# A change to a kernel

A Trainium2 kernel in raw Bass. Each change is traced through the code before it is run; then its result is given, and at the end why.

## The inputs

From the reference program:

~~~python
D_MODEL = 1024
BATCH = 1
SEQ = 256
DEPTH = 2
MEM_LEN = 256
EPS = 1e-6
N_EVEN = (DEPTH + 1) // 2
N_ODD = DEPTH // 2
MLSTM_HEADS = 4
MLSTM_DQK = 64
MLSTM_DV = 128
MLSTM_CHUNK = 64
GATE_SOFTCAP = 15.0
SB_HEADS = 4
SB_DH = 128
SB_BLOCK = 128
GDN_HEADS = 8
GDN_DK = 128
GDN_DV = 128
GDN_CONV = 4
GDN_CHUNK = 64
XA_HEADS = 4
XA_DH = D_MODEL // XA_HEADS
D_FF = 4 * D_MODEL
ML_QK = MLSTM_HEADS * MLSTM_DQK
ML_V = MLSTM_HEADS * MLSTM_DV
SB_W = SB_HEADS * SB_DH
AB_SIZES = (ML_QK, ML_QK, ML_V, ML_V, MLSTM_HEADS, MLSTM_HEADS, SB_W, SB_W, SB_W)
AB_IN = sum(AB_SIZES)
AB_OUT = ML_V + SB_W
GDN_QK = GDN_HEADS * GDN_DK
GDN_VW = GDN_HEADS * GDN_DV
GDN_CONV_CH = 2 * GDN_QK + GDN_VW
C_SIZES = (GDN_CONV_CH, GDN_VW, GDN_HEADS, GDN_HEADS)
C_IN = sum(C_SIZES)
HEAD_DIM = 64
ROPE_DIM = HEAD_DIM // 4
ROPE_THETA = 500000.0
N_FOX_HEADS = 8
N_DSA_HEADS = 8
N_MOBA_HEADS = D_MODEL // HEAD_DIM
DSA_KV_RANK = 128
DSA_NOPE_DIM = HEAD_DIM - ROPE_DIM
DSA_V_DIM = HEAD_DIM
def setup_inputs(seed=0):
    out = dict(first_inputs(seed))
    for name, value in second_inputs(seed + 1).items():
        if name != "x":
            out[name + "_2"] = value
    return out
def setup_inputs(seed=0):
    import zlib
    import numpy as np
    out = dict(_drawn_inputs(seed))
    spreads = {}
    factors = {'ab_b_i': 8.0,
     'ab_head_gain': 5.139,
     'c_head_gain': 6.787,
     'xa_norm': 8.0,
     'mem_norm': 8.0,
     'attn_norm_2': 5.035,
     'ffn_norm_2': 4.976,
     'final_norm_2': 2.839,
     'g_ckv_2': 8.0,
     'conv_b_2': 8.0}
    for name, (base, spread) in spreads.items():
        noise = np.random.default_rng([zlib.crc32(name.encode()), seed]).standard_normal(out[name].shape)
        drawn = base * np.exp(spread * noise) if base else spread * noise
        out[name] = jnp.asarray(drawn.astype(out[name].dtype))
    for name, factor in factors.items():
        out[name] = (out[name] * factor).astype(out[name].dtype)
    return out
~~~

## The kernel

This version passes the check below. Parts that the changes do not touch are left out, as marked.

~~~python
from contextlib import ExitStack
import numpy as np
import concourse.bass as bass
from concourse import mybir
F32 = mybir.dt.float32
F32R = mybir.dt.float32r
I32 = mybir.dt.int32
ACT = mybir.ActivationFunctionType
ALU = mybir.AluOpType
AX = mybir.AxisListType.X
P = 128
T = 256
TT = T // P
D = 1024
C = D // P
EPS = 1e-6
# ... lines 17 to 22 left out
BANKS = 4
ML_H, SB_H, GD_H, XA_H, FOX_H, DSA_H, IDX_H, MOBA_H = 4, 4, 8, 4, 8, 8, 4, 16
FF = 4096
FF2 = 2816
FF2_C = FF2 // P
TOPK = 64
# ... lines 29 to 52 left out
    at = 0
# ... lines 54 to 63 left out
    at = 0
# ... lines 65 to 73 left out
class Counts:
    def __init__(self, eng, sems):
        self.eng, self.sems, self.seen = eng, sems, {}
    def expect(self, name, n=1):
        self.seen[name] = self.seen.get(name, 0) + n
        return self.seen[name]
    def more(self, name, n=1):
        self.eng.wait_ge(self.sems(name), self.expect(name, n))
def build_program(nc, panels, consts_in, smalls_in, x_in, mem_in, pos_in, out):
    with ExitStack() as ctx:
        def sb(name, shape, dt=F32):
            return ctx.enter_context(nc.sbuf_tensor(name, shape, dt))
        sems = {}
        def sem(name):
            if name not in sems:
                sems[name] = ctx.enter_context(nc.semaphore(name))
            return sems[name]
        def sb_over(name, over, shape, dt, over_dt):
            with nc.sbuf_tensor(over, shape, over_dt) as other:
                pass
            return sb(name, shape, dt), other
        ring_hi = sb("ring_hi", [P, RING, PANEL * P], F32R)
        ring, ring_lo = sb_over("ring", "ring_lo", [P, RING, PANEL * P], F32, F32R)
        consts = sb("consts", [P, N_CONST])
        smalls = sb("smalls", [P, N_SMALL])
        xT = sb("xT", [P, C, T])
        x_hi = sb("x_hi", [P, C, T], F32R)
        x_lo = sb("x_lo", [P, C, T], F32R)
        memn = sb("memn", [P, C, T])
        sq = sb("sq", [P, C, T])
        scratch, mix_hi = sb_over("scratch", "mix_hi", [P, C, T], F32, F32R)
        mixT, mix_lo = sb_over("mixT", "mix_lo", [P, C, T], F32, F32R)
        WORK = 17208
        work, work_r = sb_over("work", "work_parts", [P, WORK], F32, F32R)
        rstd = sb("rstd", [P, 2, 2 * T])
# ... lines 109 to 114 stand in the diff
        def const(name, rows=P):
            at, n = CONSTS[name]
            return consts[0:rows, at:at + n]
        def small(name, rows=P):
            at, n = SMALLS[name]
            return smalls[0:rows, at:at + n]
        ident, tri, rot = const("ident"), const("tri"), const("rot")
        ones = const("ones")[:, 0:P]
        eps = const("eps")
# ... lines 124 to 132 left out
        def pair(ap):
            return ap.rearrange("p (a b) -> p a b", b=T)
# ... lines 135 to 177 left out
        ev = area(0, 17, T)
        EV_IQ, EV_IK, EV_KR, EV_CKV, EV_DQ, EV_FQ, EV_FK = 0, 2, 3, 4, 5, 9, 13
        fv, dv = (area(4352 + 1040 * i, 2 * 8, 65) for i in range(2))
        dk = area(6432, 4, T)
# ... lines 182 to 188 left out
        iw = area(13056, 2, 4)
        top8 = area(13064, 2, 8)
        rope_tmp = sq[:, 2:4, :]
        mo_q, mo_k, mo_v = area(0, 8, T), area(2048, 8, T), area(4096, 2 * 16, 65)
        mo_diag, mo_norm = area(6176, P), area(6176 + P, TT)
# ... lines 194 to 210 left out
        def _(sp):
            first = CONSTS["ident"][0]
            sp.dma_start(xT[:, :, :], x_in).then_inc(sem("stream_here"), 16)
# ... lines 214 to 220 left out
            sp.dma_start(memn[:, :, :], mem_in).then_inc(sem("memory_here"), 16)
# ... lines 222 to 229 left out
            sp.wait_ge(sem("renewed"), 2 * C)
            sp.dma_start(out, xT[:, :, :]).then_inc(sem("stored"), 16)
            sp.wait_ge(sem("stored"), 16)
        @block.gpsimd
        def _(pool):
# ... lines 235 to 248 left out
        norm_banks = []
        @block.tensor
        def _(pe):
            told = Counts(pe, sem)
            state = {"head": 0, "block": 0, "used": 0, "act": 0, "dve": 0}
            owner = {"act": [], "dve": []}
            def bank(who, freed_by):
                n = state[who]
                state[who] += 1
                if freed_by == "norm_used":
                    norm_banks.append(n)
                if n >= BANKS:
                    name, value = owner[who][n - BANKS]
                    pe.wait_ge(sem(name), value)
                owner[who].append((freed_by, told.expect(freed_by)))
                return (ps_act if who == "act" else ps_dve)[:, n % BANKS, :]
            def mm(o, lhsT, rhs, start, stop, full=None):
                ins = pe.matmul(o, lhsT, rhs, start=start, stop=stop, skip_group_check=True)
                mark(ins, full)
# ... lines 268 to 278 left out
            def project(who, freed_by, src, k_chunks, m_tiles, need=None, skip=(), then=None, after=None):
                for m0 in range(0, m_tiles, 2):
                    o = bank(who, freed_by)
                    for m in range(m0, m0 + 2):
                        half, k = o[:, (m - m0) * T:(m - m0 + 1) * T], 0
                        while k < k_chunks:
                            n, b0 = divmod(state["block"], PANEL)
                            s, blocks = n % RING, min(PANEL - b0, k_chunks - k)
                            state["block"] += blocks
                            if m in skip:
                                pe.wait_ge(sem("lo_made"), 2 * n + 2)
                                state["used"] += 1
                                k += blocks
                                continue
                            arriving = need and m == 0
                            if b0 == 0 and not arriving:
                                pe.wait_ge(sem("hi_made"), n + 1)
                            for i in range(2):
                                for b in range(b0, b0 + blocks):
                                    kk, cols = k + b - b0, slice(b * P, (b + 1) * P)
                                    last = kk == k_chunks - 1
                                    if i == 0:
                                        if arriving:
                                            need(kk)
                                            low_ready(n, b)
                                        mm(half, ring_hi[:, s, cols], src[0][:, kk, :], kk == 0, False)
                                        mm(half, ring_hi[:, s, cols], src[1][:, kk, :], False, False)
                                    if i == 1 and not arriving:
                                        low_ready(n, b)
                                    if i == (0 if arriving else 1):
                                        state["used"] += b == PANEL - 1
                                        full = last and (m == m0 + 1 or m + 1 in skip)
                                        mm(half, ring_lo[:, s, cols], src[0][:, kk, :], False, last,
                                           who if full else None)
                            k += blocks
                    if then and m0 == 0:
                        then()
                    if after:
                        after(m0 // 2)
# ... lines 318 to 337 left out
            def narrow(o, w, src, lo, hi, who=None):
                for k in range(C):
                    mm(o, w[:, k, lo:hi], src[:, k, :], k == 0, k == C - 1, who if k == C - 1 else None)
            def norm_sums(added=0):
                o = bank("act", "norm_used")
                chunks = ([0, 1] if added else []) + list(range(2 * added, C))
                for k in chunks:
                    if k == 0 and added:
                        told.more("squares_added")
                    elif k % 2 == 0:
                        told.more("squared")
                    mm(o[:, 0:T], ones, sq[:, k, :], k == 0, k == chunks[-1], "act" if k == chunks[-1] else None)
            def pairs_of(name):
                def need(k):
                    if k % 2 == 0:
                        told.more(name)
                return need
            x_parts, mix_parts = (x_hi, x_lo), (mix_hi, mix_lo)
# ... lines 356 to 371 left out
                        pe.wait_ge(sem("act_out"), at[h])
# ... lines 373 to 381 left out
            def attend(name, pairs, keys, values, bias=None):
                at = {}
                feats = told.seen.get("mix_lo", 0)
                for s in range(pairs + 4):
# ... lines 386 to 406 left out
                        pe.wait_ge(sem("act_out"), at[p])
# ... lines 408 to 415 left out
                    if s >= 4:
                        p = s - 4
                        pe.wait_ge(sem("head_scaled"), told.seen["head_scaled"] - min(1, pairs + 3 - s))
# ... lines 419 to 423 left out
            def out_project_chunks(feats):
                project("dve", "resid", mix_parts, C, 8, need=lambda k: pe.wait_ge(sem("mix_lo"), feats + k + 1))
# ... lines 426 to 428 left out
            def xa():
                project("dve", "xa_q", x_parts, C, 8, need=pairs_of("stream_parts"),
                        then=lambda: norm_sums(added=4))
                pe.wait_ge(sem("xa_q"), told.seen["xa_q"])
# ... lines 433 to 442 left out
            def mlp(l):
                hidden_from[f"w1_{l}"] = state["dve"] % BANKS
                project("dve", "hidden", x_parts, C, FF // P, need=pairs_of("stream_parts"),
                        then=lambda: norm_sums(added=4))
                at = told.seen["hidden"] - FF // P // 2
                project("dve", "resid", (h_hi, h_lo), FF // P, C,
                        need=lambda k: pe.wait_ge(sem("hidden"), at + k // 2 + 1) if k % 2 == 0 else None)
            def ffn(l):
                hidden_from[f"up{l}"] = state["dve"] % BANKS
                project("dve", "ff_hidden", x_parts, C, 2 * FF2_C, need=pairs_of("stream_parts"),
                        then=lambda: norm_sums(added=4))
                at = told.seen["ff_hidden"] - FF2_C
                project("dve", "resid", (f_hi, f_lo), FF2_C, C,
                        need=lambda k: pe.wait_ge(sem("ff_hidden"), at + k + 1))
# ... lines 457 to 507 left out
            pe.wait_ge(sem("act_out"), sb_at)
# ... lines 509 to 520 left out
            pe.wait_ge(sem("act_out"), told.seen["act_out"])
# ... lines 522 to 538 left out
            project("dve", "resid", mix_parts, C, 8,
                    need=lambda k: told.more("mix_parts", 3 if k == 0 else 1) if k in (0, 2) else None)
# ... lines 541 to 573 left out
            for half in range(2):
# ... lines 575 to 626 left out
                pe.wait_ge(sem("t_ready"), told.seen["t_ready"])
                at = {}
                for hh in range(HALF):
# ... lines 630 to 632 left out
                    at[hh] = told.seen["act_out"]
                for hh in range(HALF):
                    pe.wait_ge(sem("act_out"), at[hh])
                    o = bank("act", "act_out")
                    mm(o[:, 0:P], gd_kd[:, 2 * hh, :], gd_y[:, 2 * hh, :], True, True, "act")
                    at[hh] = told.seen["act_out"]
                for hh in range(HALF):
                    pe.wait_ge(sem("act_out"), at[hh])
# ... lines 641 to 643 left out
                    at[hh] = told.seen["act_out"]
                for hh in range(HALF):
                    h = half * HALF + hh
                    pe.wait_ge(sem("act_out"), at[hh])
# ... lines 648 to 651 left out
            def delta_norms(i):
                for g in {1: (0, 1), 2: (2, 3)}.get(i, ()):
                    pe.wait_ge(sem("osq"), osq_at + 2 * g + 2)
                    mm(bank("act", "norm_used"), ones, sq[:, 2 * g:2 * g + 2, :], True, True, "act")
            osq_at = told.seen["osq"] - GD_H
            memory_side(delta_norms)
# ... lines 658 to 681 stand in the diff
            pe.wait_ge(sem("roped"), told.seen["roped"])
            for t in range(TT):
                for i in range(2):
                    o = bank("act", "idx_relu")
                    r = slice(64 * i, 64 * i + 64)
                    for g in range(2):
                        mm(o[:, g * T:(g + 1) * T], ev[r, EV_IQ + g, t * P:(t + 1) * P], ev[r, EV_IK, :], True,
                           True, "act" if g else None)
            told.more("ckv")
            w_uk, w_uv = small("w_uk_2"), small("w_uv_2")
            for g0 in range(0, 4, 2):
                o = bank("dve", "dsa_keys")
                for j in range(2):
                    mm(o[:, j * T:(j + 1) * T], w_uk[:, (g0 + j) * P:(g0 + j + 1) * P], ckv_n, True, True,
# ... lines 696 to 703 stand in the diff
            told.more("gate_rows")
            def fox_bias(h, o):
                mm(o, sel_r[:, h * P:(h + 1) * P], spread_rows(rows_r), True, False)
            told.more("values_ones", 2)
            told.more("sel_ready")
            feats = attend("fox", FOX_H // 2,
                           lambda p, r: (ev[r, EV_FQ + p, :], ev[r, EV_FK + p, :]),
                           lambda h: [fv[:, k * 8 + h, :] for k in range(2)], bias=fox_bias)
            pe.wait_ge(sem("roped"), told.seen["roped"])
            pe.wait_ge(sem("dsa_keys"), told.seen["dsa_keys"])
            attend("dsa", DSA_H // 2,
                   lambda p, r: (ev[r, EV_DQ + p, :], dk[r, p, :]),
# ... lines 716 to 718 left out
            project("dve", "moba_qk", x_parts, C, 16, need=pairs_of("stream_parts"),
                    then=lambda: norm_sums(added=4))
            for n in range(8):
                rotate((mo_q if n < 4 else mo_k)[:, 2 * (n % 4):2 * (n % 4) + 2, :], n + 1, "moba_qk")
                if n % 2:
                    project_tokens("act", "act_out", x_parts, 1)
            pe.wait_ge(sem("roped"), told.seen["roped"])
            pe.wait_ge(sem("act_out"), told.seen["act_out"])
# ... lines 727 to 733 left out
        def _(act):
            told = Counts(act, sem)
            state = {"n": 0, "norm": 0, "split": 0}
            said, last = {}, []
            def tell(ins, name):
                said[name] = said.get(name, 0) + 1
                ins.then_inc(sem(name), 1)
                last[:] = [name]
            def settle():
                if last:
                    act.wait_ge(sem(last[0]), said[last[0]])
            def step(ins):
                tell(ins, "act_step")
                settle()
            def reach(stage, i=0):
                while state["split"] <= min(FIRST[stage] + i + LEAD, N_PANELS - 1):
                    n = state["split"]
                    state["split"] += 1
                    act.wait_ge(panel_here[n % RING], 16 * (n // RING + 1))
                    tell(act.activation(ring_hi[:, n % RING, :], ring[:, n % RING, :], ACT.Copy), "hi_made")
            def take():
                n = state["n"]
                state["n"] += 1
                settle()
                act.wait_ge(sem("act_full"), n + 1)
                return ps_act[:, n % BANKS, :]
            def copy_out(dst, scale=1.0, name="act_out", cols=2 * T, func=ACT.Copy):
                src = take()[:, 0:cols]
# ... lines 762 to 773 stand in the diff
                log_exp()
                o = take()
                r = rstd[0:rows, state["norm"] % 2, 0:cols]
                state["norm"] += 1
                step(act.activation(r, o[0:rows, 0:cols], ACT.Ln, bias=eps[0:rows, :], scale=mean))
                tell(act.activation(r, r, ACT.Exp, scale=-0.5), "rstd")
            def softmax_heads(heads, drain):
                for s in range(heads + 3):
                    if s < heads:
                        told.more("smax")
                        for t in range(2):
                            ins = act.activation(probs_sb[s % 3][:, t, :], scores_sb[s % 3][:, t, :], ACT.Exp,
                                                 bias=negmax[s % 3][:, t:t + 1], accum_out=rowsum[s % 3][:, t:t + 1])
                        tell(ins, "sexp")
                    if 2 <= s < heads + 2:
                        copy_out(probs_t[(s - 2) % 2], cols=2 * T)
                    if s >= 3:
                        drain(s - 3)
            def attend(pairs, chunk):
                for s in range(pairs + 4):
                    if s < pairs:
                        told.more("pair_max")
                        b = pair_scores[s % 3]
                        for n in range(4):
                            cols = P if n % 2 == 0 else T
                            ins = act.activation(b[:, n, 0:cols], b[:, n, 0:cols], ACT.Exp,
                                                 bias=pair_max[s % 3][:, 4 + n:5 + n])
                        tell(ins, "pair_exp")
                    if 2 <= s < pairs + 2:
                        for i in range(2):
# ... lines 804 to 811 stand in the diff
                step(act.activation(dst, dst, ACT.Exp, scale=-1.0))
                return act.activation(dst, dst, ACT.Ln, bias=1.0)
            def memory_side(l, start, stop):
                for p in range(start, stop):
                    reach(f"xk{l}", 2 * p + 1)
                    copy_out(xk[:, 2 * p:2 * p + 2, :], name="mem_keys")
                if stop == 4:
                    if l:
                        told.more("mixed", 2)
                    for p in range(4):
                        reach(f"xv{l}", 2 * p + 1)
                        copy_out(xv[:, :, p * T:(p + 1) * T], name="mem_values")
            def xa(l):
                reach(f"xq{l}", 1)
                rsqrt(T, 1.0 / D)
                reach(f"xo{l}")
                softmax_heads(XA_H, lambda h: copy_out(mixT[:, 2 * h:2 * h + 2, :], name="mix_out"))
                squares(f"xo{l}", C, 4)
            def hidden_bank():
                n = state["hidden"]
                state["hidden"] += 1
                return ps_dve[:, n % BANKS, :]
            def mlp(l):
                state["hidden"] = hidden_from[f"w1_{l}"]
                reach(f"w1_{l}", 1)
                rsqrt(T, 1.0 / D)
                for m in range(0, FF // P, 2):
                    reach(f"w1_{l}", m + 1)
                    o = hidden_bank()
                    told.more("relu")
# ... lines 842 to 848 stand in the diff
                rsqrt(T, 1.0 / D)
                for m in range(FF2_C):
                    reach(f"up{l}", 2 * m + 1)
# ... lines 852 to 855 left out
                    tell(act.activation(f_hi[:, m, :], u, ACT.Copy), "ff_hi")
                squares(f"down{l}", FF2_C, 3 if l else 4)
            log_exp()
            act.wait_ge(sem("stream_here"), 16)
            for c in range(0, C, 2):
                tell(act.activation(sq[:, c:c + 2, :], xT[:, c:c + 2, :], ACT.Square), "squared")
            reach("ab_in", -1)
            rsqrt(T, 1.0 / D)
            told.more("angles")
            act.activation(sinT[:, :], angle[:, 0, :], ACT.Sin)
            tell(act.activation(cosT[:, :], angle[:, 1, :], ACT.Sin), "tables")
# ... lines 867 to 869 left out
            for p, (dst, scale) in enumerate(drains):
                reach("ab_in", 2 * p + 1)
                copy_out(dst, scale=scale)
            reach("ab_in", 13)
# ... lines 874 to 883 left out
            drains = [(ml_q, {}), (ml_k, {"scale": 64 ** -0.5})]
            drains += [(ml_v[:, :, p * T:(p + 1) * T], {}) for p in range(2)]
            drains += [(ml_gate[:, 2 * p:2 * p + 2, :], {}) for p in range(2)]
            for s in range(SB_H + 2):
# ... lines 888 to 900 left out
                if s <= SB_H:
                    reach("ab_in", 15 + 2 * s)
                    copy_out(drains[s + 1][0], **drains[s + 1][1])
# ... lines 904 to 907 left out
            for h in range(ML_H):
                told.more("ml_d")
                for j in range(2):
                    ins = act.activation(ml_w[h % 2][:, j, :], ml_d[h % 2][:, j, :], ACT.Exp,
                                         bias=ab_cols[:, 4 * j + h:4 * j + h + 1])
# ... lines 913 to 958 left out
            for half in range(2):
                for s in range(HALF + 1):
                    if s < HALF:
                        h = half * HALF + s
                        told.more("gb")
                        for c in range(2):
                            act.activation(gd_dec[h % 2][:, c, :], gd_dec[h % 2][:, c, :], ACT.Exp,
                                           bias=gd_cols[:, 4 + c, h:h + 1])
                        act.activation(gd_eg[h % 2], gd_gb[h % 2][:, 0, P:T], ACT.Exp)
                        settle()
                        tell(act.activation(gd_kc[h % 2], gd_cols[:, 0, h:h + 1], ACT.Exp, scale=-1.0,
                                       bias=gd_gb[h % 2][:, 0, P - 1:P]), "decays")
# ... lines 971 to 980 left out
                for k in range(1, LEVELS):
                    for g in range(2):
                        y = gd_y[:, 4 * g:4 * g + 4, :]
                        act.activation(even(y, k), dense(take(), k), ACT.Copy)
                        tell(act.activation(odd(y, k), dense(const("ones"), k), ACT.Copy, scale=0.0), "y_ready")
# ... lines 986 to 988 left out
                log_exp()
                for hh in range(HALF):
                    o = take()
                    act.activation(gd_y[:, 2 * hh, :], o[:, 0:P], ACT.Copy)
                    tell(act.activation(gd_y[:, 2 * hh + 1, :], o[:, P:2 * P], ACT.Copy, scale=-1.0), "act_out")
                for j in range(2):
                    for hh in range(HALF):
                        copy_out(gd_b[:, 2 * hh + j, :], cols=P)
                for hh in range(HALF):
                    h = half * HALF + hh
                    o = take()
                    act.activation(qkv4[:, 2, h, :], o[:, 0:T], ACT.Copy)
                    tell(act.activation(sq[:, h, :], o[:, 0:T], ACT.Square), "osq")
            memory_side(1, 0, 2)
            for g in range(4):
# ... lines 1004 to 1006 left out
                    told.more("mixed")
                rsqrt(2 * T, 1.0 / P)
            memory_side(1, 3, 4)
# ... lines 1010 to 1033 stand in the diff
                copy_out(ev[:, EV_DQ + 2 * p:EV_DQ + 2 * p + 2, :], scale=0.125)
            reach("even_in", 10)
            for i in range(4):
                if i >= 2:
                    told.more("idx_used")
# ... lines 1039 to 1053 stand in the diff
            attend(DSA_H // 2, 4)
            squares("even_out", C, 4)
            ffn(0)
            reach("odd_in", 1)
            rsqrt(T, 1.0 / D)
            told.more("norm_columns", TT)
            for p in range(4):
                reach("odd_in", 2 * p + 17)
                o = pair(take())
# ... lines 1063 to 1069 stand in the diff
            squares("odd_out", C, 4)
            ffn(1)
            rsqrt(T, 1.0 / D)
        @block.vector
        def _(dve):
            told = Counts(dve, sem)
            state = {"n": 0, "norm": 0}
            said, last = {}, []
            def tell(ins, name):
                said[name] = said.get(name, 0) + 1
                ins.then_inc(sem(name), 1)
                last[:] = [name]
            def settle():
                if last:
                    dve.wait_ge(sem(last[0]), said[last[0]])
            def step(ins):
                tell(ins, "dve_step")
                settle()
            def take():
                n = state["n"]
                state["n"] += 1
                settle()
                dve.wait_ge(sem("dve_full"), n + 1)
                return ps_dve[:, n % BANKS, :]
            def factors(cols, mean=1.0 / D, rows=P, keep=None):
                n = norm_banks[state["norm"]]
                f = rstd[0:rows, state["norm"] % 2, 0:cols]
                m = ps_act[0:rows, n % BANKS, 0:cols]
                state["norm"] += 1
                settle()
                told.more("rstd")
                step(dve.scalar_tensor_tensor(m, m, EPS / mean, f, ALU.add, ALU.mult))
                step(dve.scalar_tensor_tensor(m, m, -0.5 * mean, f, ALU.mult, ALU.mult))
                keep = f if keep is None else keep
                tell(dve.scalar_tensor_tensor(keep, m, 1.5, f, ALU.add, ALU.mult), "norm_used")
                settle()
# ... lines 1106 to 1111 stand in the diff
                for c in range(C):
                    tell(dve.scalar_tensor_tensor(x[:, c, :], x[:, c, :], gain[:, c:c + 1], f, ALU.mult, ALU.mult),
                         name)
            def in_parts(hi, lo, x, cs, name):
                settle()
                step(dve.tensor_copy(hi[:, cs, :], x[:, cs, :]))
                tell(dve.tensor_tensor(lo[:, cs, :], x[:, cs, :], plain(hi[:, cs, :]), ALU.subtract), name)
            def norm(gain, x_free=None):
                f = factors(T)
                def whole(c0):
                    for c in range(c0, c0 + 2):
                        ins = dve.scalar_tensor_tensor(sq[:, c, :], xT[:, c, :], gain[:, c:c + 1], f, ALU.mult,
                                                       ALU.mult)
                    tell(ins, "dve_step")
                if x_free:
                    for c in range(0, C, 2):
                        whole(c)
                    told.more(*x_free)
                for c in range(0, C, 2):
                    if not x_free:
                        whole(c)
                    in_parts(x_hi, x_lo, sq, slice(c, c + 2), "normed")
            def residual(gain=None, add=0):
# ... lines 1135 to 1196 left out
            def softmax_heads(heads, mask):
                for s in range(heads + 1):
# ... lines 1199 to 1206 left out
                    if s:
                        h = s - 1
                        told.more("sexp")
                        step(dve.reciprocal(rowsum[h % 3][:, 2:4], rowsum[h % 3][:, 0:2]))
                        for t in range(2):
# ... lines 1212 to 1221 stand in the diff
            xa_gain, mlp_gain, ffn_gain = small("xa_norm"), small("mlp_norm"), small("ffn_norm_2")
            zero = const("zero")
            def xa(l):
                first = take()
                f = spread(factors(T), 2)
                for p in range(4):
                    o = pair(take() if p else first)
                    tell(dve.scalar_tensor_tensor(xq[:, 2 * p:2 * p + 2, :], o, (D // XA_H) ** -0.5, f, ALU.mult,
                                                  ALU.mult), "xa_q")
                softmax_heads(XA_H, pair(zero.broadcast_to((P, TT * T))))
                mix_parts([1, 1, 1, 1])
                residual(mlp_gain[:, l * C:(l + 1) * C], add=4)
            def mlp(l, gain=None):
                f = spread(factors(T), 2)
                assert state["n"] % BANKS == hidden_from[f"w1_{l}"]
                for m in range(0, FF // P, 2):
                    o = pair(take())
                    tell(dve.scalar_tensor_tensor(o, o, 0.0, f, ALU.max, ALU.mult), "relu")
                    cs = slice(m, m + 2)
                    told.more("hidden_hi")
                    tell(dve.tensor_tensor(h_lo[:, cs, :], o, plain(h_hi[:, cs, :]), ALU.subtract), "hidden")
                residual(gain, 4 if gain is not None else 3)
            def ffn(l, gain, add):
                f = spread(factors(T), 2)
                w = small("conv_w_2").rearrange("p (l m j) -> p l m j", l=2, j=3)[:, l]
                bias = small("conv_b_2")[:, l * FF2_C:(l + 1) * FF2_C]
# ... lines 1248 to 1285 left out
            norm(small("mix_norm")[:, 0:C])
# ... lines 1287 to 1289 left out
            dve.tensor_scalar(r(3), o[0:ML_H, 0:T], small("ab_b_i", ML_H), None, ALU.add)
            tell(dve.tensor_scalar(r(4), o[0:ML_H, T:2 * T], small("ab_b_f", ML_H), None, ALU.add), "gate_sums")
            told.more("gate_logs")
            one = const("ones", 8)
# ... lines 1294 to 1297 left out
            tell(dve.scalar_tensor_tensor(r(6), r(4), -1.0, r(1), ALU.mult, ALU.subtract), "gate_scans")
            def gained(name, n, gain):
                w = small(name).rearrange("p (k c) -> p k c", c=n)
                for k in range(C):
# ... lines 1302 to 1307 stand in the diff
                if s == 2:
                    memory_f = factors(T)
                if s < SB_H:
# ... lines 1311 to 1314 left out
                if s:
                    z = sb_z[(s - 1) % 2]
                    o = pair(take())
                    step(dve.tensor_tensor(z, z, o, ALU.subtract))
                    tell(dve.tensor_tensor(z, z, strict, ALU.add), "sb_arg")
            renorm(memn, small("mem_norm"), "memory_normed", memory_f)
            tell(dve.tensor_copy(ab_cols[:, 0:8], take()[:, 0:8]), "cols")
            causal_t = causal_mask("causal_t")
            def ml_rows(h):
                o = take()
                dve.scalar_tensor_tensor(ml_d[h % 2], spread(o[:, 0:T], 2), -1.0, causal_t, ALU.mult, ALU.add)
# ... lines 1326 to 1419 left out
            for half in range(2):
# ... lines 1421 to 1438 left out
                def cut(k, g):
                    settle()
                    tell(dve.tensor_tensor(gd_b[:, 4 * g:4 * g + 4, :], gd_at[:, 4 * g:4 * g + 4, :],
                                      spread(levels[:, k, :], 4), ALU.mult), "b_ready")
# ... lines 1443 to 1446 left out
                for g in range(2):
# ... lines 1448 to 1450 left out
                    dve.tensor_tensor(gd_tt[:, gs, :], spread(ident, 4), gd_b[:, gs, :], ALU.subtract)
                    tell(dve.tensor_tensor(gd_t[:, gs, :], spread(ident, 4), o, ALU.subtract), "t_ready")
# ... lines 1453 to 1461 left out
            told.more("gate_silu", 4)
            mix_heads(0)
            mix_heads(1)
# ... lines 1465 to 1477 stand in the diff
            step(dve.tensor_scalar(r(0), r(3), -1.0, None, ALU.mult))
            step(dve.memset(plain(rows_r), 0.0))
            step(dve.tensor_copy(rows_r[0:8, :], r(0)))
# ... lines 1481 to 1488 stand in the diff
            for i in range(4):
                told.more("idx_relu")
                t, first = divmod(i, 2)
                for ii in range(2):
                    ih = first + 2 * ii
                    rr = idx_r[i % 2][:, ii, :]
                    if ih == 0:
                        ins = dve.tensor_scalar(idx_acc[:, t, :], rr, iw[:, t, 0:1], None, ALU.mult)
                    else:
                        ins = dve.scalar_tensor_tensor(idx_acc[:, t, :], rr, iw[:, t, ih:ih + 1], idx_acc[:, t, :],
                                                       ALU.mult, ALU.add)
# ... lines 1500 to 1529 stand in the diff
                                              ALU.mult), "moba_qk")
            for n in range(8):
                rope((mo_q if n < 4 else mo_k)[:, 2 * (n % 4):2 * (n % 4) + 2, :])
            tell(dve.memset(mo_v[:, :, 64:65], 1.0), "values_ones")
# ... lines 1534 to 1536 left out
            renorm(xT, small("final_norm_2"), "renewed")
# ... lines 1538 to 1545 left out
def weight_stream(i):
    wi, e = i["ab_w_in"][0], i["w_in_even_2"][0]
    at = np.cumsum([0, 256, 256, 512, 512, 4, 4, 512, 512, 512])
    mq, mk, mv, mo, _, _, sq_, sk, sv = (wi[:, at[n]:at[n + 1]] for n in range(9))
    at = np.cumsum([0, 512, 512, 512, 8, 512, 128, 16, 256, 64, 4])
    fq, fk, fv, _, dq, ckv, kr, iq, ik, _ = (e[:, at[n]:at[n + 1]] for n in range(10))
    pad = np.zeros((D, 48), e.dtype)
# ... lines 1553 to 1572 left out
def small_operands(i):
    s = np.zeros((P, N_SMALL), i["x"].dtype)
    def put(name, a):
        at, n = SMALLS[name]
# ... lines 1577 to 1587 left out
    narrow = {"w_if": w[:, 1536:1544], "w_ba": i["c_w_in"][0][:, 4096:4112],
# ... lines 1589 to 1599 left out
        at, n = CONSTS[name]
# ... lines 1601 to 1652 left out
~~~

## The check

Each version is built for the chip and then run in the instruction-level simulator with its race detector on. The run must end, and the outputs must be finite and agree with the reference within bounds. A version can fail by a data race, a semaphore race, a deadlock, NaN or inf, wrong values, a read of memory that it has not written, or a refusal by the build. The simulator fills memory that was never written with NaN and refuses most reads of bytes that still belong to an earlier tile.

## Change 1, to the kernel above

~~~diff
--- before.py
+++ after.py
@@ -109,6 +109,8 @@
         cosT = sb("cosT", [P, T])
         sinT = sb("sinT", [P, T])
         stream_f = sb("stream_f", [P, T])
+        norm_col = sb("norm_col", [P, TT])
+        both_gain = sb("both_gain", [P, C])
         ps_act = ctx.enter_context(nc.psum_tensor("ps_act", [P, BANKS, 2 * T], F32))
         ps_dve = ctx.enter_context(nc.psum_tensor("ps_dve", [P, BANKS, 2 * T], F32))
         panel_here = [sem(f"panel_here{i}") for i in range(RING)]
@@ -658,24 +660,30 @@
             out_project()
             xa()
             mlp(1)
-            norm_sums(added=3)
-            norm_sums()
-            def gates_even():
+            def norms_and_gates_even():
+                o = bank("act", "norm_used")
+                told.more("squares_added")
+                for k in range(2):
+                    mm(o[:, 0:T], ones, sq[:, k, :], k == 0, k == 1)
+                for k in range(C):
+                    if k % 2 == 0:
+                        told.more("gained_squares")
+                    mm(o[:, T:2 * T], ones, memn[:, k, :], k == 0, k == C - 1, "act" if k == C - 1 else None)
+                told.more("w_fi_gained")
                 o = bank("dve", "gate_sums")
                 w_fi = small("w_fi").rearrange("p (k c) -> p k c", k=C)
-                narrow(o[0:FOX_H, 0:T], w_fi, sq, 0, 8)
+                narrow(o[0:FOX_H, 0:T], w_fi, xT, 0, 8)
                 for t in range(TT):
                     for k in range(C):
-                        mm(o[:, T + 4 * t:T + 4 * t + 4], sq[:, k, t * P:(t + 1) * P], w_fi[:, k, 8:12], k == 0,
+                        mm(o[:, T + 4 * t:T + 4 * t + 4], xT[:, k, t * P:(t + 1) * P], w_fi[:, k, 8:12], k == 0,
                            k == C - 1, "dve" if t and k == C - 1 else None)
-            project("act", "act_out", x_parts, C, 4, need=pairs_of("normed"), then=gates_even)
+            project("act", "act_out", x_parts, C, 4, need=pairs_of("stream_parts"), then=norms_and_gates_even)
             rope_from = told.seen["act_out"]
-            project("act", "act_out", x_parts, C, 2, skip=(1,))
-            ckv_at = told.seen["act_out"]
+            project("dve", "ckv_raw", x_parts, C, 2, skip=(1,))
             told.more("tables")
             rotate(ev[:, 0:2, :], rope_from)
             rotate(ev[:, 2:4, :], rope_from)
-            pe.wait_ge(sem("act_out"), ckv_at)
+            told.more("squared")
             mm(bank("act", "norm_used")[:, 0:T], ones, sq[:, 0, :], True, True, "act")
             project("act", "act_out", x_parts, C, 4)
             dq_at = told.seen["act_out"]
@@ -696,8 +704,9 @@
                        "dve" if j else None)
             for k in range(2):
                 mm(bank("act", "act_out"), ckv_n[:, k * P:(k + 1) * P], w_uv, True, True, "act")
-            project("act", "act_out", x_parts, C, 8)
+            project("dve", "fox_qk", x_parts, C, 8)
             project_tokens("act", "act_out", x_parts, 2)
+            pe.wait_ge(sem("fox_qk"), told.seen["fox_qk"])
             rotate(ev[:, EV_DQ:EV_DQ + 2, :], dq_at)
             rotate(ev[:, EV_DQ + 2:EV_DQ + 4, :], dq_at)
             pe.wait_ge(sem("act_out"), told.seen["act_out"])
@@ -762,12 +771,16 @@
                 if len(dst.shape) == 3:
                     src = src.rearrange("p (a b) -> p a b", b=dst.shape[2])
                 tell(act.activation(dst, src, func, scale=scale), name)
-            def squares(stage, k, added=0):
+            def squares(stage, k, added=0, gain=None):
                 for c in range(0, C, 2):
                     reach(stage, -(-(c + 2) * k // PANEL) - 1)
                     told.more("resid")
                     tell(act.activation(sq[:, c:c + 2, :], xT[:, c:c + 2, :], ACT.Square),
                          "to_add" if c < 2 * added else "squared")
+                    for i in (c, c + 1) if gain is not None else ():
+                        ins = act.activation(memn[:, i, :], xT[:, i, :], ACT.Square, scale=gain[:, i:i + 1])
+                    if gain is not None:
+                        tell(ins, "gained_squares")
             def log_exp():
                 act.preload_act_table_set("natural_log_exp_and_others")
             def rsqrt(cols, mean, rows=P):
@@ -804,8 +817,6 @@
                             copy_out(pair_pt[(s - 2) % 2][:, i, :], cols=T + P)
                     if s >= 4:
                         tell(act.activation(mix_hi[:, chunk + s - 4, :], take()[:, 0:T], ACT.Copy), "mix_hi")
-            def values_out(dst):
-                tell(act.activation(dst, take().rearrange("p (t h d) -> p t h d", t=2, d=64), ACT.Copy), "act_out")
             def logs(dst, src):
                 log_exp()
                 step(act.activation(dst, src, ACT.Abs))
@@ -842,7 +853,7 @@
                     settle()
                     step(act.activation(o, o, ACT.Square))
                     tell(act.activation(h_hi[:, m:m + 2, :], pair(o), ACT.Copy), "hidden_hi")
-                squares(f"w2_{l}", FF // P, 3 if l else 4)
+                squares(f"w2_{l}", FF // P, 4, small("final_norm") if l else None)
             def ffn(l):
                 state["hidden"] = hidden_from[f"up{l}"]
                 reach(f"up{l}", 1)
@@ -1010,24 +1021,25 @@
             squares("c_out", C, 4)
             xa(1)
             mlp(1)
-            reach("even_in")
-            rsqrt(T, 1.0 / D)
-            for c in range(0, C, 2):
-                told.more("renewed", 2)
-                tell(act.activation(sq[:, c:c + 2, :], xT[:, c:c + 2, :], ACT.Square), "squared")
-            rsqrt(T, 1.0 / D)
+            reach("even_in", 1)
+            copy_out(ev[:, 0:2, :])
+            log_exp()
+            o = take()
+            both = rstd[:, state["norm"] % 2, :]
+            state["norm"] += 1
+            act.activation(both[:, 0:T], o[:, 0:T], ACT.Ln, bias=eps, scale=1.0 / D)
+            told.more("norms_joined")
+            step(act.activation(both[:, T:2 * T], o[:, T:2 * T], ACT.Ln, scale=1.0 / D))
+            tell(act.activation(both, both, ACT.Exp, scale=-0.5), "rstd")
             r = lambda i: ev_rows[0:FOX_H, i, :]
             reach("even_in", 2)
             told.more("gate_sums")
             tell(logs(r(2), r(1)), "gate_logs")
-            reach("even_in", 1)
-            copy_out(ev[:, 0:2, :])
             reach("even_in", 3)
             copy_out(ev[:, 2:4, :])
             reach("even_in", 5)
-            o = take()
-            act.activation(sq[:, 0, :], o[:, 0:T], ACT.Square)
-            tell(act.activation(ev[:, EV_CKV, :], o[:, 0:T], ACT.Copy), "act_out")
+            told.more("ckv_raw")
+            tell(act.activation(sq[:, 0, :], ev[:, EV_CKV, :], ACT.Square), "squared")
             rsqrt(T, 1.0 / P)
             for p in range(2):
                 reach("even_in", 2 * p + 7)
@@ -1039,15 +1051,16 @@
                 copy_out(idx_r[i % 2], name="idx_relu", func=ACT.Relu)
             for k in range(2):
                 copy_out(dv[:, 8 * k:8 * k + 8, 0:64])
-            for p in range(2):
-                reach("even_in", 2 * p + 11)
-                copy_out(ev[:, EV_FQ + 2 * p:EV_FQ + 2 * p + 2, :], scale=0.125)
-            for p in range(2):
-                reach("even_in", 2 * p + 15)
-                copy_out(ev[:, EV_FK + 2 * p:EV_FK + 2 * p + 2, :])
+            reach("even_in", 17)
+            told.more("norm_columns", TT)
             for p in range(2):
                 reach("even_in", 2 * p + 19)
-                values_out(fv[:, :, 0:64].rearrange("p (t h) d -> p t h d", t=2)[:, :, 4 * p:4 * p + 4, :])
+                o = pair(take())
+                for t in range(TT):
+                    ins = act.activation(fv[:, 8 * t + 4 * p:8 * t + 4 * p + 4, 0:64],
+                                         o[:, t, :].rearrange("p (h d) -> p h d", d=64), ACT.Copy,
+                                         scale=norm_col[:, t:t + 1])
+                tell(ins, "act_out")
             tell(act.activation(sel_r, const("sel"), ACT.Copy), "sel_ready")
             reach("even_out")
             attend(FOX_H // 2, 0)
@@ -1063,7 +1076,7 @@
                 for t in range(TT):
                     ins = act.activation(mo_v[:, 16 * t + 4 * p:16 * t + 4 * p + 4, 0:64],
                                          o[:, t, :].rearrange("p (h d) -> p h d", d=64), ACT.Copy,
-                                         scale=mo_norm[:, t:t + 1])
+                                         scale=norm_col[:, t:t + 1])
                 tell(ins, "act_out")
             reach("odd_out")
             attend(MOBA_H // 2, 0)
@@ -1106,6 +1119,11 @@
                 return keep
             def spread(ap, n):
                 return ap.rearrange("p (a b) -> p a b", a=1).broadcast_to((ap.shape[0], n, ap.shape[1]))
+            def norm_columns(f, diag):
+                for t in range(TT):
+                    tell(dve.tensor_tensor_reduce(diag, f[:, t * P:(t + 1) * P], ident, 1.0, 0.0, ALU.mult, ALU.add,
+                                                  norm_col[:, t:t + 1]), "norm_columns")
+                    settle()
             def renorm(x, gain, name, f=None):
                 if f is None:
                     f = factors(T)
@@ -1212,10 +1230,10 @@
                             ins = dve.tensor_scalar(probs_sb[h % 3][:, t, :], probs_sb[h % 3][:, t, :],
                                                     rowsum[h % 3][:, 2 + t:3 + t], None, ALU.mult)
                         tell(ins, "pnorm")
-            def rope(raw):
+            def rope(raw, cos=cosT[:, :], sin=sinT[:, :]):
                 o = pair(take())
-                dve.tensor_tensor(rope_tmp, o, spread(sinT[:, :], 2), ALU.mult)
-                step(dve.tensor_tensor(raw, raw, spread(cosT[:, :], 2), ALU.mult))
+                dve.tensor_tensor(rope_tmp, o, spread(sin, 2), ALU.mult)
+                step(dve.tensor_tensor(raw, raw, spread(cos, 2), ALU.mult))
                 tell(dve.tensor_tensor(raw, raw, rope_tmp, ALU.add), "roped")
             def causal_mask(name):
                 return pair(const(name))
@@ -1302,6 +1320,8 @@
                     ins = dve.tensor_scalar(w[:, k, :], w[:, k, :], gain[:, k:k + 1], None, ALU.mult)
                 tell(ins, name + "_gained")
             gained("w_ba", 16, small("mix_norm")[:, C:2 * C])
+            step(dve.tensor_tensor(both_gain[:, :], small("final_norm"), small("attn_norm_2")[:, 0:C], ALU.mult))
+            gained("w_fi", 12, both_gain[:, :])
             dve.wait_ge(sem("consts_here"), 16)
             strict, strict01 = causal_mask("strict_t"), causal_mask("strict01_t")
             for s in range(SB_H + 1):
@@ -1465,13 +1485,32 @@
             mix_parts([0, 0, 0, 0])
             residual(xa_gain[:, C:2 * C], add=4)
             xa(1)
-            mlp(1)
-            renorm(xT, small("final_norm"), "renewed")
-            norm(small("attn_norm_2")[:, 0:C])
+            mlp(1, both_gain[:, :])
+            n = norm_banks[state["norm"]]
+            F, both = stream_f[:, :], rstd[:, state["norm"] % 2, :]
+            state["norm"] += 1
+            m = ps_act[:, n % BANKS, :]
+            settle()
+            dve.wait_ge(sem("act_full"), n + 1)
+            step(dve.tensor_scalar(F, m[:, 0:T], EPS * D, None, ALU.add))
+            tell(dve.scalar_tensor_tensor(m[:, T:2 * T], F, EPS, m[:, T:2 * T], ALU.mult, ALU.add), "norms_joined")
+            told.more("rstd")
+            dve.scalar_tensor_tensor(m[:, 0:T], m[:, 0:T], EPS * D, both[:, 0:T], ALU.add, ALU.mult)
+            step(dve.tensor_tensor(m[:, T:2 * T], m[:, T:2 * T], both[:, T:2 * T], ALU.mult))
+            step(dve.scalar_tensor_tensor(m, m, -0.5 / D, both, ALU.mult, ALU.mult))
+            step(dve.scalar_tensor_tensor(F, m[:, T:2 * T], 1.5, both[:, T:2 * T], ALU.add, ALU.mult))
+            tell(dve.scalar_tensor_tensor(both[:, 0:T], m[:, 0:T], 1.5, both[:, 0:T], ALU.add, ALU.mult), "norm_used")
+            norm_columns(F, memn[:, 0, 0:P])
             r = lambda i: ev_rows[0:FOX_H, i, :]
             o = take()
-            dve.tensor_copy(iw, o[:, T:T + 8].rearrange("p (a b) -> p a b", b=4))
-            tell(dve.tensor_scalar(r(1), o[0:FOX_H, 0:T], small("b_fox_f_2", FOX_H), None, ALU.add), "gate_sums")
+            for t in range(TT):
+                dve.tensor_scalar(iw[:, t, :], o[:, T + 4 * t:T + 4 * t + 4], norm_col[:, t:t + 1], None, ALU.mult)
+            step(dve.tensor_tensor(r(1), o[0:FOX_H, 0:T], F[0:FOX_H, :], ALU.mult))
+            tell(dve.tensor_scalar(r(1), r(1), small("b_fox_f_2", FOX_H), None, ALU.add), "gate_sums")
+            cos_f, sin_f = sq[:, 4, :], sq[:, 5, :]
+            dve.tensor_tensor(cos_f, cosT[:, :], F, ALU.mult)
+            step(dve.tensor_tensor(sin_f, sinT[:, :], F, ALU.mult))
+            tell(dve.tensor_tensor(ev[:, EV_CKV, :], take()[:, 0:T], F, ALU.mult), "ckv_raw")
             told.more("gate_logs")
             step(log_sigmoid(r(1), r(2)))
             step(dve.tensor_tensor_scan(r(3), one, r(2), 0.0, ALU.mult, ALU.add))
@@ -1481,8 +1520,9 @@
             tell(dve.tensor_tensor(rows_r[32:40, :], r(0), plain(rows_r[0:8, :]), ALU.subtract), "gate_rows")
             for v in (fv, dv):
                 tell(dve.memset(v[:, :, 64:65], 1.0), "values_ones")
-            rope(ev[:, 0:2, :])
-            rope(ev[:, 2:4, :])
+            rope(ev[:, 0:2, :], cos_f, sin_f)
+            rope(ev[:, 2:4, :], cos_f, sin_f)
+            renorm(xT, small("final_norm"), "renewed", both[:, 0:T])
             f = factors(T, 1.0 / P)
             tell(dve.scalar_tensor_tensor(ckv_n, ev[:, EV_CKV, :], small("g_ckv_2"), f, ALU.mult, ALU.mult), "ckv")
             causal = causal_mask("causal")
@@ -1500,30 +1540,30 @@
                     step(ins)
                 dve.sem_inc(sem("idx_used"), 1)
             step(dve.scalar_tensor_tensor(idx_acc, idx_acc, 0.0625, causal, ALU.mult, ALU.add))
-            for _ in range(TOPK // 8):
+            for g in range(2):
+                tell(dve.tensor_tensor(dk[:, 2 * g:2 * g + 2, :], pair(take()), spread(ev[:, EV_KR, :], 2), ALU.add),
+                     "dsa_keys")
+            for i in range(TOPK // 8):
                 for t in range(TT):
                     ins = dve.max(top8[:, t, :], idx_acc[:, t, :])
                 step(ins)
                 for t in range(TT):
                     ins = dve.match_replace(idx_acc[:, t, :], top8[:, t, :], idx_acc[:, t, :], -3e38)
                 step(ins)
+                if i % 2:
+                    at = (EV_FQ if i < 4 else EV_FK) + 2 * (i // 2 % 2)
+                    tell(dve.scalar_tensor_tensor(ev[:, at:at + 2, :], pair(take()), 0.125 if i < 4 else 1.0,
+                                                  spread(F, 2), ALU.mult, ALU.mult), "fox_qk")
             step(dve.tensor_scalar(dsa_mask, idx_acc, -2e38, -BIG, ALU.is_gt, ALU.mult))
             step(dve.tensor_tensor(dsa_mask, dsa_mask, causal, ALU.add))
-            for g in range(2):
-                tell(dve.tensor_tensor(dk[:, 2 * g:2 * g + 2, :], pair(take()), spread(ev[:, EV_KR, :], 2), ALU.add),
-                     "dsa_keys")
-            rope(ev[:, EV_DQ:EV_DQ + 2, :])
-            rope(ev[:, EV_DQ + 2:EV_DQ + 4, :])
+            rope(ev[:, EV_DQ:EV_DQ + 2, :], cos_f, sin_f)
+            rope(ev[:, EV_DQ + 2:EV_DQ + 4, :], cos_f, sin_f)
             attend("fox", FOX_H // 2, causal, 0)
             attend("dsa", DSA_H // 2, dsa_mask, 4)
             residual(ffn_gain[:, 0:C], add=4)
             ffn(0, small("attn_norm_2")[:, C:2 * C], 4)
             f = factors(T)
-            for t in range(TT):
-                ins = dve.tensor_tensor_reduce(mo_diag, f[:, t * P:(t + 1) * P], ident, 1.0, 0.0, ALU.mult,
-                                               ALU.add, mo_norm[:, t:t + 1])
-                tell(ins, "norm_columns")
-                settle()
+            norm_columns(f, mo_diag)
             for n in range(8):
                 raw = (mo_q if n < 4 else mo_k)[:, 2 * (n % 4):2 * (n % 4) + 2, :]
                 tell(dve.scalar_tensor_tensor(raw, pair(take()), 0.125 if n < 4 else 1.0, spread(f, 2), ALU.mult,
~~~

### Trace

**Step 1. Hunks in order.**
- Buffers: `norm_col` [P,2] and `both_gain` [P,8] are added in SBUF.
- PE: the two norms become one `ps_act` bank with two halves. The gates read raw `xT`. `ckv` moves to `ps_dve` ("ckv_raw") and the fox q/k projection moves to `ps_dve` ("fox_qk").
- ACT: `squares` gains a second output in `memn` ("gained_squares"). `values_out` goes. `mlp(1)` uses `added=4`. The joint norm, the `ckv` square and the scaled fox values change.
- DVE: adds `norm_columns`, `rope` arguments, `gained("w_fi")`, `mlp(1, both_gain)`, the joint norm with "norms_joined", scaled `iw`, gates and `ckv`, and a late `renorm(xT)`. `dsa_keys` moves earlier and the fox drains sit inside the top-k loop.

**Step 2. Is the algebra right?** Bank half 0 holds S = sum x², half 1 holds G = sum (g·x)² with g = `final_norm`. The two norms compose to F = 1/sqrt(G/D + eps·(S/D + eps)). DVE sets `F` = S + EPS·D, then half 1 = F·EPS + G. ACT takes Ln with scale 1/D and Exp with -0.5. The Newton step uses (S+EPS·D)·both, times -0.5/D·both, plus 1.5, times both. This matches `factors`. `both_gain` = final·attn goes into `x_parts` and `w_fi`, and the column factor F is applied at the drains, so the values agree.

**Step 3. Do the squares counts agree?** ACT with `added=4` tells "to_add" for c = 0, 2, 4, 6. DVE `residual(gain, 4 if gain is not None else 3)` now gets 4. PE waits one "squares_added" and reads `sq` chunks 0 and 1. "gained_squares" is told four times and waited at k = 0, 2, 4, 6. The one `told.more("squared")` on PE meets the `ckv` square; the eight removed norm squares and chunk-6 tells have their waits removed too. The counts agree.

**Step 4. Bank order on `ps_act`.** PE: tiles 0 and 1 (bank A), `then` gives the norm (B), tiles 2 and 3 (C). ACT: `copy_out(ev[:, 0:2, :])`, the norm take, and `copy_out(ev[:, 2:4, :])`. These agree. On both ACT and DVE `state["norm"]` rises by one, and one "norm_used" is told for the one bank.

**Step 5. Bank order on `ps_dve`.** PE: gates, ckv, rotate, rotate, two keys banks, four fox banks, two rotates. DVE: `o = take()`, the ckv take, rope, rope, two in `dsa_keys`, takes at i = 1, 3, 5, 7, and two ropes. At i=1 `at` is EV_FQ, at i=3 EV_FQ+2, at i=5 EV_FK, at i=7 EV_FK+2. The order matches, and ckv's bank is marked full because `m + 1 in skip`.

**Step 6. Who touches bank B, and when?** PE marks its last matmul with "act", raising `act_full` to n+1. Two engines wait for that same value.
ACT: `o = take()` waits `act_full` >= n+1, then `act.activation(both[:, 0:T], o[:, 0:T], ACT.Ln, ...)` reads half 0. Only after that comes `told.more("norms_joined")`.
DVE: `dve.wait_ge(sem("act_full"), n + 1)`, then `step(dve.tensor_scalar(F, m[:, 0:T], EPS * D, ...))` reads half 0, and the next instruction reads and writes `m[:, T:2 * T]`, telling "norms_joined".
Is there any edge between ACT's first Ln and these two? "norms_joined" holds only ACT's second Ln. `told.more("rstd")` on DVE comes after both DVE accesses. Neither `settle()` crosses engines. So nothing orders ACT's Ln against DVE's first two instructions.

**Step 7. Is that a conflict?** `bank` gives `ps_act[:, n % BANKS, :]`, 2·T = 512 fp32 = 2048 bytes, exactly one bank, on all 128 partitions. The bytes overlap only as read against read; the DVE write is to the other half. The Trainium skill's PSUM page says that ScalarE and VectorE on one bank and quadrant at once collide, reads against reads and disjoint columns included, and that the chip does not arbitrate. In the old `factors`, `told.more("rstd")` preceded the first PSUM access, so the removal of that order is new here. The suspicion stands as an unordered bank access.

**Step 8. `xT` and `memn`.** PE's `narrow` reads `xT`; `renorm(xT, ...)` follows DVE's gate `take()`, whose mark is on the last gate matmul. ACT's gained squares precede `act_full` of B. `norm_columns(F, memn[:, 0, 0:P])` follows the same wait, so PE's reads of `memn` are over. "renewed" still totals 2·C for `sp`.

**Step 9. `sq` planes.** `rope_tmp` is planes 2 and 3, `cos_f` and `sin_f` are 4 and 5, and the ckv square is plane 0. PE read planes 0 and 1 before bank B filled, and ACT waits "ckv_raw" before writing plane 0. The late ropes precede the attends. No overlap is printed.

**Step 10. `norm_col`, `iw` and `rstd`.** `norm_columns` settles after each column; ACT waits TT before the fox values, then TT more for moba. The second writing comes after attention and ffn have consumed the values. `both[:, 0:T]` is read by `renorm` before the next `factors`, which uses the other slot. All close.

**Step 11. Could it hang?** PE waits "fox_qk" after the tokens; the DVE drains need only idx results that ACT gave before `reach("even_in", 17)`. ACT's wait for "norms_joined" needs only `act_full`. No cycle appears. DVE's earlier write of `dk` (6432 to 7456) could meet `idx_acc`, whose placement is in lines left out; that is not guessed at.

**Step 12. Operand rules.** DVE instructions in the new norm have one PSUM tensor input each; `scale=gain[:, i:i + 1]` is a [P,1] operand. `w_fi` has 12 columns per chunk and is gained once, with PE waiting "w_fi_gained". These are legal.

**Step 13. Weighing.** Values, counts and bank order hold. The single fault found is in step 6: ACT's Ln and DVE's `tensor_scalar` and following write are released by the same `act_full` value onto one PSUM bank. The forecast is a bank conflict reported as a data race. The remaining doubt is whether the detector judges by bank or by overlapping bytes.

Verdict before the run: it fails with a data race (chance of passing: 40 in 100).

### Result

The version failed with a data race.

~~~text
PsumBankConflict: PSUM bank conflict (core 0): Activation READ(ps_act) and the earlier DVE READ(ps_act) both use PSUM bank 3, partitions 0-31, and nothing orders them: the earlier instruction is DVE instruction #752 and engine Activation is only synchronized with DVE instructions through #751.
Prior Instruction I-18346 : DVE TensorScalarPtr wait:S[act_full]>=132 out=[dt.float32@stream_f_set:[[256, 128], [1, 256]]] in=[dt.float32@ps_act_set+1536:[[2048, 128], [1, 256]], 0.001024] op0=AluOpType.add reverse0=False op1=AluOpType.bypass reverse1=False apply_transpose=False is_tensor_scalar_addr=False is_scalar_tensor_tensor=False is_tensor_tensor_scan=False negate_second_output=False  update:S[dve_step]++1
Current Instruction I-15852 : ACT Activation wait:S[act_full]>=132 out=[dt.float32@rstd_set:[[1024, 128], [1, 256]]] in=[dt.float32@ps_act_set+1536:[[2048, 128], [1, 256]], dt.float32@consts_set+1:[[4675, 128], [1, 1]], 0.0009765625, 0] func=ActivationFunctionType.Ln 
Prior Instruction Traceback:
  File 
~~~

## Trying a fix

Step 6 found this fault: DVE #752 is the `tensor_scalar` into `stream_f`, and ACT's first `Ln` shares its `act_full` wait of 132. ACT is synchronized only through #751, although both read bank 3. ACT must wait for "norms_joined" before either `Ln`.

~~~diff
--- before.py
+++ after.py
@@ -1028,6 +1028,6 @@
             both = rstd[:, state["norm"] % 2, :]
             state["norm"] += 1
+            told.more("norms_joined")
             act.activation(both[:, 0:T], o[:, 0:T], ACT.Ln, bias=eps, scale=1.0 / D)
-            told.more("norms_joined")
             step(act.activation(both[:, T:2 * T], o[:, T:2 * T], ACT.Ln, scale=1.0 / D))
             tell(act.activation(both, both, ACT.Exp, scale=-0.5), "rstd")
~~~

"norms_joined" is told by DVE's second access, after `step` has settled the first, so both precede either `Ln`. DVE leaves half 0 unchanged until "rstd", so the values stay, and no count changes. DVE needs only `act_full` to tell it, so no cycle arises. The remaining risk is a hidden fault after this point, chiefly the earlier `dk` write, whose overlap with `idx_acc` depends on lines left out. Chance of passing: 80 in 100.

The patched version passed the check.

The run confirms the order: with ACT's wait for "norms_joined" ahead of both Lns, the check passes, and the earlier `dk` write brought no report. The patched version was not run on a chip. The patch cures the fault. It gives up only the overlap of ACT's first Ln with DVE's first two instructions on the bank, and keeps the rest of the change.

## Why change 1 failed

The deciding rule, from the Trainium skill's PSUM page and the message alike, is that two engines on one bank and quadrant need an order, reads included. In the kernel before the change, `factors` had `told.more("rstd")` ahead of every PSUM access.

On a chip the overlap, not run, can raise `PSUM_COLLISION` and return wrong data, by the same page.

The trace in hindsight. The forecast was right. Step 6 decided it: one `act_full` value releases both engines, and "norms_joined" holds only the second Ln. Step 7 supplied the bank rule.

Step 3 is loose in "the eight removed norm squares": the removed loop runs c = 0, 2, 4, 6, which is four activations and four tells over eight chunks. With the chunk-6 tell that makes five, against five removed "squared" waits, so its balance holds.

Step 11 left `idx_acc`'s placement open on left-out lines. The failing run does not settle it, but the patched version keeps that code and met no report.

The doubt in step 13 is settled: the message objects to a read against a read, so the detector judges by bank, not by a byte hazard.

To carry over. When a change lets two of TensorE, ScalarE and VectorE use the same quadrant of one PSUM bank, check that every pair of their accesses, reads included, is ordered, directly or through other waits, by a semaphore raised once the earlier access is done; a common "bank is full" semaphore that releases two engines orders neither against the other.
